# A change to a kernel

A Trainium2 kernel in Tile. Each change is traced through the code before it is run; then its result is given, and at the end why.

## The inputs

From the reference program:

~~~python
D_MODEL = 2048
BATCH = 1
SEQ = 256
DEPTH = 1
GDN_HEADS = D_MODEL // 256
GDN_HEAD_DIM = 128
GDN_WIDTH = GDN_HEADS * GDN_HEAD_DIM
CONV_WIDTH = 4
CHUNK = 64
DSA_HEADS = D_MODEL // 256
DSA_HEAD_DIM = 128
DSA_WIDTH = DSA_HEADS * DSA_HEAD_DIM
IDX_HEADS = D_MODEL // 256
IDX_HEAD_DIM = 64
TOPK_MAX = 256
Q_BLOCK = 128
REL_BUCKETS = 32
REL_MAX_DIST = 128
D_FF = -(-8 * D_MODEL // (3 * 256)) * 256
DEEPNORM_ALPHA = (2 * DEPTH) ** 0.25
DEEPNORM_BETA = (8 * DEPTH) ** -0.25
LN_EPS = 1e-5
RMS_EPS = 1e-6
SPLIT_SIZES = (
    3 * GDN_WIDTH,
    GDN_HEADS,
    GDN_HEADS,
    GDN_WIDTH,
    DSA_WIDTH, DSA_WIDTH, DSA_WIDTH,
    IDX_HEADS * IDX_HEAD_DIM,
    IDX_HEAD_DIM,
    IDX_HEADS,
    D_MODEL,
    D_MODEL,
)
D_IN = sum(SPLIT_SIZES)
kernel_name = 'hybrid_gdn_dsa_deepnorm_block'
_drawn_inputs = setup_inputs
def setup_inputs(seed: int = 0) -> dict:
    key = jax.random.key(seed)
    ks = jax.random.split(key, 16)
    f32 = jnp.float32
    def nrm(k, shape, scale):
        return jax.random.normal(k, shape, f32) * scale
    x = nrm(ks[0], (BATCH, SEQ, D_MODEL), 1.0)
    rel_bias = nrm(ks[1], (REL_BUCKETS, DSA_HEADS), 0.5)
    w_in = nrm(ks[2], (DEPTH, D_MODEL, D_IN), D_MODEL ** -0.5)
    conv_w = nrm(ks[3], (DEPTH, CONV_WIDTH, 3 * GDN_WIDTH), CONV_WIDTH ** -0.5)
    a_log = jnp.log(jax.random.uniform(ks[4], (DEPTH, GDN_HEADS), f32, 1.0, 16.0))
    dt = jnp.exp(jax.random.uniform(ks[5], (DEPTH, GDN_HEADS), f32, math.log(1e-3), math.log(1e-1)))
    dt_bias = dt + jnp.log(-jnp.expm1(-dt))
    gdn_norm_w = 1.0 + nrm(ks[6], (DEPTH, GDN_HEAD_DIM), 0.02)
    w_branch_a = nrm(ks[7], (DEPTH, GDN_WIDTH, D_MODEL), GDN_WIDTH ** -0.5)
    w_branch_b = nrm(ks[8], (DEPTH, DSA_WIDTH, D_MODEL), DSA_WIDTH ** -0.5)
    w_out = nrm(ks[9], (DEPTH, D_MODEL, D_MODEL), DEEPNORM_BETA * D_MODEL ** -0.5)
    ln1_g = 1.0 + nrm(ks[10], (DEPTH, D_MODEL), 0.02)
    ln1_b = nrm(ks[11], (DEPTH, D_MODEL), 0.02)
    w_ffn_in = nrm(ks[12], (DEPTH, D_MODEL, 2 * D_FF), D_MODEL ** -0.5)
    w_ffn_out = nrm(ks[13], (DEPTH, D_FF, D_MODEL), DEEPNORM_BETA * D_FF ** -0.5)
    ln2_g = 1.0 + nrm(ks[14], (DEPTH, D_MODEL), 0.02)
    ln2_b = nrm(ks[15], (DEPTH, D_MODEL), 0.02)
    return {'x': x, 'rel_bias': rel_bias, 'w_in': w_in, 'conv_w': conv_w, 'a_log': a_log,
            'dt_bias': dt_bias, 'gdn_norm_w': gdn_norm_w, 'w_branch_a': w_branch_a,
            'w_branch_b': w_branch_b, 'w_out': w_out, 'ln1_g': ln1_g, 'ln1_b': ln1_b,
            'w_ffn_in': w_ffn_in, 'w_ffn_out': w_ffn_out, 'ln2_g': ln2_g, 'ln2_b': ln2_b}
def setup_inputs(seed=0):
    import zlib
    import numpy as np
    out = dict(_drawn_inputs(seed))
    spreads = {}
    factors = {'gdn_norm_w': 23.3,
     'ln1_g': 2.751,
     'ln1_b': 2.789,
     'ln2_g': 21.509,
     'ln2_b': 21.274,
     'rel_bias': 6.121}
    for name, (base, spread) in spreads.items():
        noise = np.random.default_rng([zlib.crc32(name.encode()), seed]).standard_normal(out[name].shape)
        drawn = base * np.exp(spread * noise) if base else spread * noise
        out[name] = __import__('jax').numpy.asarray(drawn.astype(out[name].dtype))
    for name, factor in factors.items():
        out[name] = (out[name] * factor).astype(out[name].dtype)
    return out
~~~

## The kernel

This version passes the check below. Parts that the changes do not touch are left out, as marked.

~~~python
import math
from contextlib import ExitStack
import concourse.bass as bass
import concourse.tile as tile
from concourse import mybir
from concourse._compat import with_exitstack
F32 = mybir.dt.float32
F32R = mybir.dt.float32r
U32 = mybir.dt.uint32
AF = mybir.ActivationFunctionType
OP = mybir.AluOpType
AX = mybir.AxisListType
PSUM = bass.MemoryType.PSUM
DRAM = bass.MemoryType.DRAM
P = 128
S = 256
D = 2048
KT = D // P
H = 8
NTB = S // P
D_FF = 5632
FT = D_FF // P
ALPHA = 2.0 ** 0.25
LN_EPS = 1e-5
RMS_EPS = 1e-6
HD_SCALE = 128 ** -0.5
BIG = 1e30
TAKEN = -3e38
TOPK = 64
LEAD = 70
LN1_AHEAD = ((20, 20, 20), (38, 32, 22))
X1T_WAIT = ((5, 1, 1, 1), (6, 1, 2, 2))
# ... lines 33 to 42 stand in the diff
OUT_AT = (8, 9, 10)
LN2_LOAD = (5, 7, 9, 11)
FETCH = (6, 8, 11, 14, 15, 18)
HELD = 4
N_WARM = 9
C_ID, C_TRI, C_ONE, C_M1, C_M2, C_M3, C_LV, C_SH = 0, 128, 256, 384, 512, 640, 768, 960
C_N = 1088
@with_exitstack
def block_kernel(ctx: ExitStack, tc: tile.TileContext, xT, x, cpack, onehot, relb, convw, alog, dtb, gnw,
                 ws, wws, win, wz, wgt, wba, wbb, woa, wob, wfi, wfg, wfo, ln1g, ln1b, ln2g, ln2b, out):
    nc = tc.nc
    cst = ctx.enter_context(tc.tile_pool(name="cst", bufs=1, side="left"))
    wp = ctx.enter_context(tc.tile_pool(name="wp", bufs=4, side="left"))
    sm = ctx.enter_context(tc.tile_pool(name="sm", bufs=1, side="left"))
    acc = ctx.enter_context(tc.tile_pool(name="acc", bufs=4, space=PSUM))
    aux = ctx.enter_context(tc.tile_pool(name="aux", bufs=4, space=PSUM))
    dr = ctx.enter_context(tc.tile_pool(name="dr", bufs=1, space=DRAM))
    def ps_aux():
        return aux.tile([P, 512], F32, name="aux", tag="aux")
    def ps_acc():
# ... lines 63 to 65 left out
    def chunk(src, pool=None, lead=LEAD):
        n = src.shape[1]
        pool = pool or wp
        with tc.high_priority(offset=lead):
            raw = wp.tile([P, n], F32, name="raw", tag="raw")
            nc.sync.dma_start(raw, src)
            hi = pool.tile([P, n], F32R, name="hi", tag="hi")
            nc.scalar.copy(hi, raw)
            lo = pool.tile([P, n], F32R, name="lo", tag="lo")
            nc.vector.tensor_sub(lo, raw, hi.bitcast(F32))
        return hi, lo
# ... lines 77 to 79 left out
    def start(gen, at_once=False):
        chains.append([gen, clock[0] + (next(gen) if at_once else 0)])
# ... lines 82 to 96 left out
    def event(name):
        done[name] = clock[0]
# ... lines 99 to 101 left out
    def ws_mm(pss, hi, lo, k0, kn, rh, rl, ncol):
        per = hi.shape[1] // (ncol * P)
        hv = hi.rearrange("p (k c) -> p k c", k=per)
        lv = lo.rearrange("p (k c) -> p k c", k=per)
        for kk in range(per):
            k = k0 + kk
            for c in range(ncol):
                o = pss[c // 2][:, (c % 2) * S:(c % 2 + 1) * S]
# ... lines 110 to 116 left out
    def group_ws(srcs):
        pss = [ps_acc(), ps_acc()]
        for ci, src in enumerate(srcs):
            hi, lo = chunk(src)
            hv = hi.rearrange("p (k c) -> p k c", k=4)
            lv = lo.rearrange("p (k c) -> p k c", k=4)
            for kk in range(4):
# ... lines 124 to 128 left out
                for c in range(2):
                    nc.tensor.matmul(pss[c][:, :S], lv[:, kk, cs[c]], xh[:, k, :], start=False, stop=(k == KT - 1),
# ... lines 131 to 133 left out
    def join(dst, ps):
        t = p1.tile([P, S], F32, name="half2", tag="half2", bufs=2)
        nc.scalar.copy(t, ps[:, S:])
        nc.vector.tensor_add(dst, ps[:, :S], t)
    def xs_mm(ps, hi, lo, ci, n, lh, ll, tb):
        hv = hi.rearrange("p (k c) -> p k c", k=2)
        lv = lo.rearrange("p (k c) -> p k c", k=2)
# ... lines 141 to 147 left out
    def block_xs(srcs, lh, ll, ps=ps_acc):
        pss = [ps(), ps()]
        for ci, src in enumerate(srcs):
            hi, lo = chunk(src)
            for tb in range(NTB):
                xs_mm(pss[tb], hi, lo, ci, len(srcs), lh, ll, tb)
            tick()
        return pss
    def block_xs_stag(srcs, lh, ll, extra, after):
        pss = [ps_acc(), ps_acc()]
        n = len(srcs)
        held = []
        for ci, src in enumerate(srcs):
            hi, lo = chunk(src, extra if n - 8 <= ci < n - 4 else None)
            xs_mm(pss[0], hi, lo, ci, n, lh, ll, 0)
            if ci < n - 8:
                xs_mm(pss[1], hi, lo, ci, n, lh, ll, 1)
            else:
                held.append((ci, hi, lo))
            tick()
        after(0, pss[0])
        for ci, hi, lo in held:
            xs_mm(pss[1], hi, lo, ci, n, lh, ll, 1)
            tick()
        after(1, pss[1])
    def split(hi, lo, src):
        nc.scalar.copy(hi, src)
        nc.vector.tensor_sub(lo, src, hi.bitcast(F32))
    def bc(ap, shape):
        return ap.to_broadcast(shape)
    def mm3(o, sh, sl, hi, lo, first, last):
        nc.tensor.matmul(o, sh, hi, start=first, stop=False)
        nc.tensor.matmul(o, sh, lo, start=False, stop=False)
        nc.tensor.matmul(o, sl, hi, start=False, stop=last)
    def pair_chunks(src, q, pool=None):
        return [chunk(src[2 * q + j], pool) for j in range(2)]
    def plain(bank, cks, sh, sl, q, j, n, tb, last, first=False):
        k = 2 * q + (j + n) % 2
        ts = slice(tb * P, tb * P + P)
        hi, lo = cks[j]
        cs = slice(n * 512, (n + 1) * 512)
        mm3(bank[2 * tb + n], sh[:, k, ts], sl[:, k, ts], hi[:, cs], lo[:, cs], first and j == 0, last and j == 1)
    def plain_pair(bank, src, sh, sl, q, first, last):
        cks = pair_chunks(src, q)
        for j in range(2):
            for n in range(2):
# ... lines 194 to 223 stand in the diff
        mm3(bank[1], *form(3), *b22, False, False)
        mm3(bank[0], sh[:, kb, t0], sl[:, kb, t0], *b21, False, False)
        tick()
        mm3(wbank[3], *form(0), *t1, first, last)
        mm3(wbank[2], *form(2), *t3, first, last)
        mm3(wbank[1], *form(1), *t2, first, last)
        mm3(bank[2], sh[:, kb, t1s], sl[:, kb, t1s], *t4, False, False)
        tick()
    def forms(g, a1, a2, b1, b2):
        nc.vector.tensor_sub(g[0], a2, b2)
# ... lines 234 to 243 left out
    X2 = [xpool.tile([P, KT // 4, 2, S], F32R, name=f"X2_{i}") for i in range(4)]
    XH = [t[:, :, 0] for t in X2]
    XL = [t[:, :, 1] for t in X2]
    class KV:
        def __init__(self, tiles):
            self.t = tiles
# ... lines 250 to 253 left out
    rp = ctx.enter_context(tc.tile_pool(name="rp", bufs=1, side="left", reuse_waits="tile"))
    ph1 = ExitStack()
    p1 = ph1.enter_context(tc.tile_pool(name="p1", bufs=1, side="left"))
    def T(name, shape, dtype=F32, tag=None):
        return p1.tile(shape, dtype, name=name, tag=tag or name)
    s_kT, s_qT = (rp.tile([P, H, S], F32, name=n, tag=f"x1_{tb}") for tb, n in enumerate(("s_kT", "s_qT")))
    s_vT = T("s_vT", [P, H, S])
    s_rv = T("s_rv", [P, NTB, H, P])
    s_mn = T("s_mn", [P, NTB, H, P])
    s_u = T("s_u", [P, NTB * H, P])
    s_t = T("s_t", [P, NTB * H, P])
    s_in = T("s_in", [P, NTB, H, P])
    s_bm = T("s_bm", [P, H, S])
# ... lines 267 to 274 stand in the diff
    alog_t = T("alog", [P, H])
    dtb_t = T("dtb", [P, H])
    cw = T("cw", [P, 24, 4])
    gnw_t = T("gnw", [P, 1])
    oneh = s_e.rearrange("p a h d -> p (a h d)")
    def C(o, n=P, p=P):
        return cp[:p, o - P:o - P + n]
    def t16(name):
        return T(name, [P, NTB, H])
    bidx = [0]
# ... lines 285 to 293 left out
            start(chain(c, group_ws([wws[b, k] for k in range(4)]), ev if c else None, *args))
    def join_chain(c, pss, ev, dst, free=None):
        if free:
            yield free
        for i, ps in enumerate(pss):
            join(dst[:, c + i], ps)
        if ev:
            event(ev)
    def need(*names):
        for n in names:
# ... lines 304 to 311 stand in the diff
    nc.vector.memset(s_bm[:, 0], 0.0)
    a = ps_aux()
    for _ in range(N_WARM):
        nc.tensor.matmul(a[:, :P], s_bm[:, 0, :P], s_bm[:, 0, P:], start=True, stop=True)
    pk = ps_aux()
    pss = [ps_acc(), ps_acc()]
    srcs = w_in_block()
    for i in range(8):
        k0 = 2 * i
        parts = [srcs[i]] if i > 2 else [srcs[i][:, :512], srcs[i][:, 512:]]
        for j, src in enumerate(parts):
            k, n = k0 + j, 2 // len(parts)
# ... lines 324 to 326 left out
            hi, lo = chunk(src, lead=0)
            ws_mm(pss, hi, lo, k0 + j, KT, xh, xl, 4)
        if i % 2:
            ww = slice((i - 1) * 256, (i + 1) * 256)
            nc.sync.dma_start(wsr[:, ww], ws[i // 2])
            split(wsh[:, ww], wsl[:, ww], wsr[:, ww])
            ws_mm([pk], wsh[:, ww], wsl[:, ww], k0 - 2, KT, xh, xl, 1)
        if i == 5:
            nc.sync.dma_start(ident, cpack[:, C_ID:C_ID + P])
            nc.sync.dma_start(cp, cpack[:, P:])
            for dst, src in ((cw, convw), (alog_t, alog), (dtb_t, dtb), (oneh[:32, :384], onehot),
                             (oneh[:32, 384:392], relb), (gnw_t, gnw)):
                nc.sync.dma_start(dst, src)
    smT = T("smT", [P, S])
    nc.scalar.copy(smT, pk[:, :S])
    kiT = T("kiT", [P, S])
    smt = T("smt", [P, NTB, 24])
    tab = T("tab", [H, 384])
    d_tab = dr.tile([16, H, 384], F32, name="d_tab")
    gc, egc, beta = t16("gc"), t16("egc"), t16("beta")
    kd = T("kd", [P, H])
# ... lines 348 to 350 left out
    def rsqrt(dst, src, n):
        nc.gpsimd.tensor_tensor(dst, src, n, op=OP.pow)
    def taps(y, src, c):
        nc.scalar.activation(y, src, AF.Copy, scale=cw[:, c, 3:4])
        for j in (1, 2, 3):
            nc.vector.scalar_tensor_tensor(y[:, j:], src[:, :S - j], cw[:, c, 3 - j:4 - j], y[:, j:],
                                           op0=OP.mult, op1=OP.add)
    def conv_first(dst, pss):
        for i in range(4):
            taps(dst[:, i, :], pss[i // 2][:, (i % 2) * S:(i % 2 + 1) * S], 8 + i)
        nc.scalar.activation(dst[:, 0:4], dst[:, 0:4], AF.Silu)
    def conv_chain(c, pss, ev, dst, c0):
        pres = []
        for ps in pss:
            pre = p1.tile([P, S], F32, name="pre", tag="pre", bufs=2)
# ... lines 366 to 368 left out
        for i, pre in enumerate(pres):
            taps(dst[:, c + i, :], pre, c0 + c + i)
        yield 1
        nc.scalar.activation(dst[:, c:c + 2], dst[:, c:c + 2], AF.Silu)
        if ev:
            event(ev)
    def v4(a):
        return a.rearrange("p (h j) -> p h j", h=4)
    def quad(fn, ps=ps_aux):
# ... lines 378 to 381 left out
    def gates_chain():
        yield 1
        a = ps_aux()
        nc.tensor.matmul(a[:, :S], C(C_SH, P, 64), smT[0:64, :], start=True, stop=True)
        nc.vector.tensor_copy(kiT, a[:, :S])
        a = ps_aux()
        for tb in range(NTB):
            nc.tensor.transpose(a[:, tb * 24:(tb + 1) * 24], smT[64:88, tb * P:(tb + 1) * P], ident[64:88, 64:88])
        nc.vector.tensor_copy(smt.rearrange("p a b -> p (a b)"), a[:, :48])
        a = ps_aux()
        nc.tensor.matmul(a[:H, :384], oneh[:32, 384:392], oneh[:32, :384], start=True, stop=True)
        nc.scalar.copy(tab, a[:H, :384])
        nc.gpsimd.dma_start(d_tab.rearrange("r h x -> h r x"), bc(tab[:, None, :], [H, 16, 384]))
        u = t16("u")
        nc.vector.tensor_add(u, smt[:, :, 8:16], bc(dtb_t[:, None, :], [P, NTB, H]))
# ... lines 397 to 402 left out
        ea = T("ea", [P, H])
        nc.scalar.activation(ea, alog_t, AF.Exp)
        w1 = t16("w1")
        nc.vector.tensor_scalar(w1, eu, 1.0, None, op0=OP.add)
        dl = t16("dl")
        nc.vector.scalar_tensor_tensor(dl, w1, -1.0, eu, op0=OP.add, op1=OP.subtract)
# ... lines 409 to 415 left out
        nc.vector.scalar_tensor_tensor(sp, u, 0.0, lw, op0=OP.max, op1=OP.add)
        g = t16("g")
        nc.vector.scalar_tensor_tensor(g, sp, -1.0, bc(ea[:, None, :], [P, NTB, H]), op0=OP.mult, op1=OP.mult)
        nc.vector.tensor_scalar(eb, eb, 1.0, None, op0=OP.add)
        nc.vector.reciprocal(beta, eb)
        yield 5
        a = ps_aux()
# ... lines 423 to 425 left out
        a = ps_aux()
# ... lines 427 to 430 left out
        for tb in range(NTB):
            s_t4 = s_e[:, tb]
            for hh in range(2):
                hs = slice(hh * 4, hh * 4 + 4)
                a = quad(lambda o, i: nc.tensor.transpose(o, bc(gc[:, tb, hh * 4 + i:hh * 4 + i + 1], [P, P]), ident))
                nc.vector.tensor_tensor(s_t4[:, hs, :], v4(a), bc(gc[:, tb, hs, None], [P, 4, P]), op=OP.subtract)
            nc.vector.tensor_tensor(s_mn[:, tb], bc(C(C_M1)[:, None, :], [P, H, P]), s_t4, op=OP.subtract)
            nc.vector.tensor_tensor(s_in[:, tb], bc(C(C_M2)[:, None, :], [P, H, P]), s_t4, op=OP.add)
            nc.scalar.activation(s_mn[:, tb], s_mn[:, tb], AF.Exp)
            nc.scalar.activation(s_in[:, tb], s_in[:, tb], AF.Exp)
            yield 1
        nc.gpsimd.memset(s_u, 0.0)
        event("decay")
    def sumsq_q(h0):
# ... lines 445 to 447 left out
        for tb in range(NTB):
            a = quad(lambda o, i: nc.tensor.transpose(o, sq[:, i, tb * P:(tb + 1) * P], ident))
            nc.vector.tensor_reduce(ssq[:, tb, h0:h0 + 4, None], v4(a), axis=AX.X, op=OP.add)
# ... lines 451 to 454 left out
    def merge(b):
        n = P // (2 * b)
        hi = (64, P) if n == 1 else (0, P)
        w = 64 if n == 1 else 96
        uv = s_u.rearrange("p t (n two b) -> p t n two b", two=2, b=b)
        if n == 1:
            mp, up = mnv[:, :, 0:64], s_u[:, :, 0:64]
        else:
            mp = s_sq.rearrange("p (t c) -> p t c", c=64)
            up = s_e.rearrange("p a h d -> p (a h d)")[:, 0:1024].rearrange("p (t c) -> p t c", c=64)
            nc.scalar.copy(up.rearrange("p t (n b) -> p t n b", n=n), uv[:, :, :, 0, :])
        for q in range(2):
            a = ps_aux()
            for i in range(8):
                t = q * 8 + i
                nc.tensor.matmul(a[0:64, i * 64:(i + 1) * 64], mp[hi[0]:hi[1], t, :], uv[hi[0]:hi[1], t, :, 1, :],
                                 start=True, stop=True)
            dst = s_ak[0:64, q * 512:(q + 1) * 512]
            if q % 2:
                nc.vector.tensor_copy(dst, a[0:64])
            else:
                nc.scalar.copy(dst, a[0:64])
                yield 1
        for q in range(4):
            a = ps_aux()
            for i in range(4):
                nc.tensor.transpose(a[0:64, i * w:(i + 1) * w], up[0:w, q * 4 + i, :], ident[0:w, 0:w])
            dst = s_t[0:64, q * 4:q * 4 + 4, 0:w]
            src = a[0:64, 0:4 * w].rearrange("p (t d) -> p t d", t=4)
            if q % 2:
                nc.vector.tensor_copy(dst, src)
# ... lines 486 to 490 left out
        for q in range(2):
# ... lines 492 to 496 left out
            dst = uv[0:w, q * 8:q * 8 + 8, :, 1, :]
# ... lines 498 to 503 left out
    def key_chain():
# ... lines 505 to 508 left out
        for tb in range(NTB):
            for hh in range(2):
# ... lines 511 to 514 left out
                hs = slice(hh * 4, hh * 4 + 4)
# ... lines 516 to 519 left out
                nc.vector.tensor_scalar(ssk[:, tb, hs], ssk[:, tb, hs], RMS_EPS, None, op0=OP.add)
                nc.vector.reciprocal(rk2[:, tb, hs], ssk[:, tb, hs])
                nc.vector.scalar_tensor_tensor(nb[:, tb, hs], rk2[:, tb, hs], -1.0, beta[:, tb, hs],
# ... lines 523 to 529 left out
        nc.scalar.copy(s_sq.rearrange("p (t n b) -> p t n b", n=2, b=32),
                       mnv.rearrange("p t (n two b) -> p t n two b", two=2, b=32)[:, :, :, 0, :])
        nc.vector.tensor_mul(nbe, nb, egc)
        nc.gpsimd.tensor_mul(rkb, rk, beta)
        sef = s_e.rearrange("p a h d -> p (a h d)")
# ... lines 535 to 545 left out
        for i in range(1, 32):
            m, j = (i + 1) // 2, i + i % 2
            nc.vector.tensor_tensor(td[:, :m, :j], xd[:, :m, :j], bc(md[:, i:i + 1, :j], [P, m, j]), op=OP.mult)
            nc.vector.tensor_reduce(xd[:, :m, i:i + 1], td[:, :m, :j], axis=AX.X, op=OP.add)
# ... lines 550 to 552 left out
        for h in range(2):
            nc.scalar.dma_start(d_x.rearrange("b t (m two) j -> two (b t) m j", two=2)[h], xd[h * 64:h * 64 + 64])
        yield 2
        for b in range(4):
            nc.scalar.dma_start(s_u[b * 32:(b + 1) * 32, :, b * 32:(b + 1) * 32], d_x[b].rearrange("t c j -> c t j"))
        yield INV_WAIT
        yield "qc1s"
        yield from merge(32)
        yield from merge(64)
        event("inv")
    def query_chain():
        yield "qc0"
        yield 3
        yield from sumsq_q(0)
        yield "qc1"
        yield 3
        yield from sumsq_q(4)
        event("qc1s")
        nc.vector.tensor_scalar(ssq, ssq, RMS_EPS, None, op0=OP.add)
# ... lines 572 to 575 left out
        for tb in range(NTB):
            for hh in range(2):
# ... lines 578 to 580 left out
                iv = s_in[:, tb, hh * 4:hh * 4 + 4]
                nc.vector.tensor_mul(iv, v4(a), iv)
                yield 1
        event("intra")
    vn = s_e
# ... lines 586 to 594 left out
    def value_chain():
        for h0, ev in ((0, "vc0"), (4, "vc1")):
            yield ev
            yield VT_WAIT
            for tb in range(NTB):
                a = quad(lambda o, i: nc.tensor.transpose(o, s_vT[:, h0 + i, tb * P:(tb + 1) * P], ident))
                nc.vector.tensor_mul(s_rv[:, tb, h0:h0 + 4], v4(a), bc(rkb[:, tb, h0:h0 + 4, None], [P, 4, P]))
        event("vt")
# ... lines 603 to 605 left out
        for a, hs in heads4(lambda o, h: nc.tensor.transpose(o, s_kT[:, h, 0:P], ident)):
            nc.vector.tensor_mul(kdec[:, hs], a, bc(kd[:, hs, None], [P, 4, P]))
        for a, hs in heads4(lambda o, h: mm1(o, s_u[:, h, :], s_rv[:, 0, h, :])):
            nc.scalar.copy(vn[:, 0, hs], a)
        yield 2
        for a, hs in heads4(lambda o, h: mm1(o, kdec[:, h, :], vn[:, 0, h, :])):
            nc.scalar.copy(st[:, hs], a)
        yield 1
        for a, hs in heads4(lambda o, h: mm1(o, s_in[:, 0, h, :], vn[:, 0, h, :])):
            nc.scalar.copy(so[:, 0, hs], a)
        yield 1
        for a, hs in heads4(lambda o, h: mm1(o, s_kT[:, h, P:], st[:, h, :])):
            for i in range(4):
                h = hs.start + i
                nc.vector.scalar_tensor_tensor(s_rv[:, 1, h], a[:, i], nbe[:, 1, h:h + 1], s_rv[:, 1, h],
                                               op0=OP.mult, op1=OP.add)
        yield 1
        for a, hs in heads4(lambda o, h: mm1(o, s_qT[:, h, P:], st[:, h, :])):
            nc.vector.tensor_mul(so[:, 1, hs], a, bc(egc[:, 1, hs, None], [P, 4, P]))
        yield 1
        for a, hs in heads4(lambda o, h: mm1(o, s_u[:, H + h, :], s_rv[:, 1, h, :])):
            nc.scalar.copy(vn[:, 1, hs], a)
        event("v1")
        yield 2
        for a, hs in heads4(lambda o, h: mm1(o, s_in[:, 1, h, :], vn[:, 1, h, :])):
            nc.vector.tensor_add(so[:, 1, hs], a, so[:, 1, hs])
        for tb in range(NTB):
            sqo = vn[:, tb]
            nc.scalar.activation(sqo, so[:, tb], AF.Square)
            nc.vector.tensor_reduce(fo[:, tb, :, None], sqo, axis=AX.X, op=OP.add)
        nc.vector.scalar_tensor_tensor(fo, fo, 1.0 / P, rq2, op0=OP.mult, op1=OP.mult)
        nc.vector.tensor_scalar(fo, fo, RMS_EPS, None, op0=OP.add)
        rsqrt(fo, fo, half)
        nc.gpsimd.tensor_mul(fo, fo, rq)
        event("o")
    qiT = s_bm[:, 0:4]
    am = {}
    def index_chain():
        yield "qi"
        yield 1
        for tb in range(NTB):
            ns = P * (tb + 1)
            nh = 512 // ns
            sc = T(f"sc{tb}", [P, ns])
            for g0 in range(0, H, 2 * nh):
                pair = [ps_aux(), ps_aux()]
# ... lines 652 to 656 left out
                for odd in range(2):
                    rel = p1.tile([P, 512], F32, name="rel", tag="rel", bufs=2)
                    nc.scalar.activation(rel, pair[odd], AF.Relu)
                    for i in range(nh):
# ... lines 661 to 665 left out
                        else:
                            nc.vector.scalar_tensor_tensor(sc, r, wcol, sc, op0=OP.mult, op1=OP.add)
                yield 2
            nc.vector.tensor_add(sc[:, ns - P:], sc[:, ns - P:], C(C_M3))
            wk = T(f"wk{tb}", [P, ns])
            m8 = T(f"m8{tb}", [P, 8])
# ... lines 672 to 676 left out
            nc.vector.tensor_scalar(wk, wk, 0.5 * TAKEN, -BIG, op0=OP.is_gt, op1=OP.mult)
            nc.vector.tensor_add(wk[:, ns - P:], wk[:, ns - P:], C(C_M3))
            am[tb] = wk
        for b in range(8):
            nc.gpsimd.dma_start(s_bm[b * 16:(b + 1) * 16],
                                bass.AP(tensor=d_tab.tensor, offset=d_tab.offset + 127 - 16 * b,
                                        ap=[[H * 384 - 1, 16], [384, H], [1, S]]))
        event("mask")
    qbT = s_vT
    vb = s_u.rearrange("p (a h) d -> p a (h d)", a=NTB)
# ... lines 687 to 692 stand in the diff
        yield "o"
        yield 1
        for tb in range(NTB):
            ns = P * (tb + 1)
            nh = 512 // ns
            L = lg[tb]
            nc.gpsimd.tensor_tensor(L, s_bm[:, :, S - ns:], bc(am[tb][:, None, :], [P, H, ns]), op=OP.add)
            for g0 in range(0, H, nh):
                a = ps_aux()
                for i in range(nh):
# ... lines 703 to 705 left out
                nc.vector.scalar_tensor_tensor(lv, a.rearrange("p (h t) -> p h t", h=nh), HD_SCALE, lv,
                                               op0=OP.mult, op1=OP.add)
                if g0 + nh == 4:
                    yield 1
            mx = T(f"mx{tb}", [P, H])
            nc.vector.tensor_reduce(mx[:, :, None], L, axis=AX.X, op=OP.max, negate=True)
            sume = T(f"sume{tb}", [P, H])
# ... lines 713 to 718 left out
        event("lg")
        yield 4
        for a, hs in heads4(lambda o, h: nc.tensor.transpose(o, lg[0][:, h, :], ident)):
            nc.scalar.copy(pt0[:, hs], a)
        yield 1
        for q in range(4):
            a = quad(lambda o, i: nc.tensor.transpose(o, lg[1][:, q * 2 + i // 2, (i % 2) * P:(i % 2 + 1) * P], ident))
            dst = pt1[:, q * 4:q * 4 + 4].rearrange("p h d -> p (h d)")
            if q % 2:
                nc.vector.tensor_copy(dst, a)
            else:
                nc.scalar.copy(dst, a)
# ... lines 731 to 737 stand in the diff
                    h = hh * 4 + i
                    for kb in range(tb + 1):
                        nc.tensor.matmul(o, vb[:, kb, h * P:(h + 1) * P], pt0[:, h] if tb == 0 else pt1[:, h * 2 + kb],
                                         start=(kb == 0), stop=(kb == tb))
                a = quad(pv)
                hs = slice(hh * 4, hh * 4 + 4)
                split(oh_[:, hs, tb * P:(tb + 1) * P], ol_[:, hs, tb * P:(tb + 1) * P], v4(a))
            yield 1
        event("ob")
    zt = s_rv.rearrange("p a h d -> p a (h d)")
    def out_gate_chain():
        yield "z"
        nc.scalar.activation(s_rv, s_rv, AF.Silu)
        for tb in range(NTB):
            for h in range(H):
                nc.vector.scalar_tensor_tensor(so[:, tb, h], so[:, tb, h], fo[:, tb, h:h + 1], s_rv[:, tb, h],
                                               op0=OP.mult, op1=OP.mult)
# ... lines 755 to 764 stand in the diff
        event("oa")
    for ch in (gates_chain, key_chain, query_chain, value_chain, index_chain, attend_chain, out_gate_chain):
        start(ch())
    conv_first(s_kT, pss)
    event("kc0")
    for dst, h0, c0, ev in ((s_kT, 4, 12, "kc1"), (s_qT, 0, 0, "qc0"), (s_qT, 4, 4, "qc1"),
                            (s_vT, 0, 16, "vc0"), (s_vT, 4, 20, "vc1")):
        groups(conv_chain, ev, dst[:, h0:h0 + 4], c0)
    groups(join_chain, "qi", qiT)
    def token_block(dst, j, *free):
        pss = block_xs(w_in_block(), xh, xl)
        need(*free)
        for tb, ps in enumerate(pss):
            nc.scalar.copy(dst[:, tb, j * 512:(j + 1) * 512], ps)
    groups(join_chain, None, qbT[:, :4], "vt")
    groups(join_chain, None, qbT[:, 4:])
# ... lines 781 to 806 stand in the diff
        ks = slice(2 * q % 4, 2 * q % 4 + 2)
        nc.vector.tensor_add(x32, XH[q // 2][:, ks].bitcast(F32), XL[q // 2][:, ks].bitcast(F32))
        forms([g[:, j] for j in range(4)], x32[:, 0, :P], x32[:, 0, P:], x32[:, 1, :P], x32[:, 1, P:])
        split(*dst, g)
    def sums_chain(v, wbank):
        p1_, n6, n7, n5 = wbank
        nc.scalar.copy(v[0], p1_)
        nc.scalar.copy(v[2], n6)
        nc.vector.tensor_sub(v[2], v[2], p1_)
        nc.vector.tensor_add(v[1], n5, v[2])
# ... lines 817 to 825 stand in the diff
                at[q]()
            if q in sevens:
# ... lines 828 to 853 stand in the diff
        a = quad(lambda o, i: nc.tensor.transpose(o, src[tb][:, (j * 4 + i) * P:(j * 4 + i + 1) * P], ident))
        split(XH[j][:, :, tb * P:(tb + 1) * P], XL[j][:, :, tb * P:(tb + 1) * P], v4(a))
    def merged_chain(j):
        yield 1 if j < 3 else 2
        for tb in range(NTB):
            with tc.high_priority(offset=LEAD):
                transposed_split(ga, j, tb)
            yield 1
        if 2 * j in OQ:
# ... lines 863 to 895 stand in the diff
                nc.vector.tensor_add(gv, gv, gb[tb][:, js])
        start(merged_chain(j))
    x1 = [None, None]
    stats = {}
    def out_block(tb, g, n):
        j = 2 * g + n
        return x1[tb][:, j * 512:(j + 1) * 512]
    def seven_chain(g, wbank, m):
        p1_, n6, n7, n5 = wbank
        v11, v12, v21, v22 = (out_block(tb, g, n) for tb in range(NTB) for n in range(2))
        def scaled(v, other, op=OP.add):
            nc.vector.scalar_tensor_tensor(v, v, ALPHA, other, op0=OP.mult, op1=op)
        nc.scalar.copy(m, n6)
# ... lines 909 to 917 left out
        scaled(v21, m, OP.subtract)
# ... lines 919 to 925 left out
    def load_x():
        for tb in range(NTB):
            x1[tb] = rp.tile([P, D], F32, name=f"x1_{tb}", tag=f"x1_{tb}")
            nc.gpsimd.dma_start(x1[tb], x[:, tb, :])
    bank = x_group(woa, OQ, ps_acc, ps_aux, gates_form, home,
                   lambda wbank: seven_chain(0, wbank, mnv.rearrange("p t d -> p (t d)")[:, 1024:1536]), {2: load_x})
    finish()
    for tb in range(NTB):
        for n in range(2):
            add_out(tb, 0, n, bank[2 * tb + n])
    ph1.close()
    d_x1 = dr.tile([NTB, P, D], F32, name="d_x1")
# ... lines 938 to 940 left out
    def h_tile(pool, i):
        hH[i], hL[i] = (pool.tile([P, 4, S], F32R, name=f"{hl}{i}", tag=f"{hl}{i}") for hl in ("hH", "hL"))
    d_h = dr.tile([FT // 4, 2, P, 1024], F32, name="d_h")
    def passing():
        return [hp_.tile([P, 4, S], F32R, name="pass", tag=f"{hl}0") for hl in ("hH", "hL")]
    def put_out(i, hl):
        for j, t in enumerate(hl):
# ... lines 948 to 959 left out
    def ln_load(pool, gsrc, bsrc):
        gt = pool.tile([P, D], F32, name="lng")
        bt = pool.tile([P, D], F32, name="lnb")
        nc.gpsimd.dma_start(gt, bass.AP(tensor=gsrc.tensor, offset=gsrc.offset, ap=[[0, P], [1, D]]))
        nc.gpsimd.dma_start(bt, bass.AP(tensor=bsrc.tensor, offset=bsrc.offset, ap=[[0, P], [1, D]]))
        return gt, bt
    def add_res(tb, j, ps):
        v = x1[tb][:, j * 512:(j + 1) * 512]
        nc.vector.scalar_tensor_tensor(v, v, ALPHA, ps, op0=OP.mult, op1=OP.add)
        nc.vector.bn_stats(stats[tb][:, j, :], v)
    def ln(tb, gt, bt, after, ahead=(0, 0, 0)):
        def first(j):
            v = x1[tb][:, j * 512:(j + 1) * 512]
            nc.vector.scalar_tensor_tensor(v, v, mv[:, 0:1], gt[:, j * 512:(j + 1) * 512],
                                           op0=OP.subtract, op1=OP.mult)
        def second(j):
            v = x1[tb][:, j * 512:(j + 1) * 512]
            nc.vector.scalar_tensor_tensor(v, v, rs, bt[:, j * 512:(j + 1) * 512], op0=OP.mult, op1=OP.add)
            after(j, v)
        with tc.high_priority(offset=ahead[0]):
# ... lines 980 to 982 left out
            nc.vector.tensor_scalar(ve, mv[:, 1:2], LN_EPS, None, op0=OP.add)
            rs = sm.tile([P, 1], F32, name="rs", tag="rs", bufs=2)
            rsqrt(rs, ve, hv)
            first(0)
        with tc.high_priority(offset=ahead[1]):
            second(0)
        with tc.high_priority(offset=ahead[2]):
            for j in (1, 2, 3):
                first(j)
                second(j)
    g1, b1 = ln_load(gp, ln1g, ln1b)
    for tb, ps in enumerate(block_xs([wob[0, i] for i in range(8)], xh, xl, ps_aux)):
        add_res(tb, 2, ps)
    def x1T_chain(tb):
        for j in range(4):
            yield X1T_WAIT[tb][j]
            with tc.high_priority(offset=3 * LEAD):
                transposed_split(x1, j, tb)
        if tb:
            event("x1")
    def wo_last(tb, ps):
        ahead = LN1_AHEAD[tb]
        with tc.high_priority(offset=ahead[0]):
# ... lines 1006 to 1010 left out
    for tag, shape, dtype, n in (("v", [P, 512], F32, 4), ("fg", [P, 2, 4, P], F32, 1),
                                 ("gs", [P, 2, 2, 4, P], F32R, 1)):
        fp.tile(shape, dtype, name=tag, tag=tag, bufs=n)
    def fv():
        return fp.tile([P, 512], F32, name="v", tag="v", bufs=4)
    def gated(tb, ps):
        pv = ps.rearrange("p (f two c) -> p f two c", two=2, c=P)
# ... lines 1018 to 1031 left out
    block_xs_stag([wfi[0, k] for k in range(8)], xh, xl, ex,
                  lambda tb, ps: start(h_chain(0, tb, gated(tb, ps), ps_aux)))
# ... lines 1034 to 1038 left out
    for tag, dtype, i in (("wraw", F32, 7), ("wt", F32, 8), ("thi", F32R, 9), ("tlo", F32R, 10)):
        f_home[tag] = [0, [hp2.tile([P, 1024], dtype, name=f"f_{tag}", tag=f"{hl}{i}") for hl in ("hH", "hL")]]
# ... lines 1041 to 1045 left out
    def f_forms_chain():
        yield "x1"
        for tb in range(NTB):
            yield 2
            nc.sync.dma_start(d_x1[tb], x1[tb])
        t = [rp.tile([P, 2, 2, 4, P], F32R, name="f_form", tag=f"x1_{tb}") for tb in range(NTB)]
        for i, q in enumerate((4, 2, 6)):
            yield 1
            f_form[q] = t[i // 2][:, i % 2, 0], t[i // 2][:, i % 2, 1]
            x_form(q, f_form[q], fv(), fv())
    start(f_forms_chain())
    for tb, ps in enumerate(block_xs([wfi[1, k] for k in range(8)], xh, xl)):
        start(h_chain(1, tb, gated(tb, ps), ps_acc))
    d_g = dr.tile([len(WALL), P, 1024], F32, name="d_g")
    def hidden_chain(i, bank, v, std):
        for tb in range(NTB):
            g, u = v[2 * tb:2 * tb + 2]
            nc.vector.tensor_tensor(g, bank[2 * tb], g, op=OP.subtract if tb else OP.add)
            nc.scalar.activation(g, g, AF.Silu)
            nc.vector.tensor_add(u, bank[2 * tb + 1], u)
        for tb in range(NTB):
# ... lines 1067 to 1072 left out
        with tc.high_priority(offset=LEAD // 2):
            for tb in range(NTB):
                nc.scalar.copy(hq[tb], a[tb])
        at = OUT_AT[i - 1] if i < 3 else i - 3
# ... lines 1077 to 1079 left out
        for tb in range(NTB):
# ... lines 1081 to 1084 left out
        ps = [p for p in (2 * at, 2 * at + 1) if p in WALL]
# ... lines 1086 to 1098 left out
    for i in range(1, NG + 1):
        std, shared = (ps_aux, ps_acc) if i % 2 else (ps_acc, ps_aux)
        sums = []
        def places():
            sums.extend(fv() for _ in range(4))
            return sums
        bank = x_group(wfg[i - 1], FQ[i - 1], std, shared, f_form, fhome, lambda wbank: sums_chain(places(), wbank))
        if i == NG:
            h_tile(hp2, 7)
        start(hidden_chain(i, bank, sums, std), at_once=True)
# ... lines 1109 to 1111 left out
        return wq.tile([P, 1024], F32 if tag in ("wt", "wraw") else F32R, name=tag, tag=tag,
                       bufs=2 if tag in ("wt", "wraw") else 3)
# ... lines 1114 to 1119 left out
    def group(g, ps_std, ps_w, n):
        nonlocal wq, mp_
        bank = [ps_std() for _ in range(4)]
        for q in range(n):
# ... lines 1124 to 1134 left out
            if q == WQ[g][0]:
                wbank = [ps_w() for _ in range(4)]
# ... lines 1137 to 1153 left out
        src = (ln2g, ln2b)[i // 2]
        ln2_t.append(hp_.tile([P, 1024], F32, name=f"ln2_{i}", tag=("hH0", "hL0", "hH1", "hL1")[i]))
        nc.gpsimd.dma_start(ln2_t[i], bass.AP(tensor=src.tensor, offset=src.offset + i % 2 * 1024, ap=[[0, P], [1, 1024]]))
    bank = group(0, ps_aux, ps_acc, FT // 2)
    assert not chains
    for tb in range(NTB):
        for n in range(2):
            add_out(tb, 0, n, bank[2 * tb + n])
    bank = group(1, ps_acc, ps_aux, FT // 2 - HELD)
    wqs.close()
    ex2 = fh.enter_context(tc.tile_pool(name="ex2", bufs=4, side="left", reuse_waits="tile"))
    held = []
# ... lines 1166 to 1193 left out
def _consts():
# ... lines 1195 to 1214 left out
    oh = (np.arange(32)[:, None] == bucket[None, :]).astype(np.float32)
    return c, oh
def _arrays(i):
# ... lines 1218 to 1243 left out
    c, oh = _consts()
# ... lines 1245 to 1260 left out
        "wba": tiled(np.asarray(i["w_branch_a"])[0], 2),
        "wbb": tiled(np.asarray(i["w_branch_b"])[0], 2),
# ... lines 1263 to 1287 left out
~~~

## The check

Each version is built for the chip and then run in the instruction-level simulator with its race detector on. The run must end, and the outputs must be finite and agree with the reference within bounds. A version can fail by a data race, a semaphore race, a deadlock, NaN or inf, wrong values, a read of memory that it has not written, or a refusal by the build. The simulator fills memory that was never written with NaN and refuses most reads of bytes that still belong to an earlier tile. Tile gives a tile its slot at its first write; tiles of one tag take their slots in the order in which the code first writes them, while other ready work may be reordered; a deadlock over slots is found when the kernel is built. The race detector takes semaphore waits and drains, with what follows from them, as order. Queue order serves between TensorE's matmuls and transposes, except in the row-tile case below; on another engine it does not order a compute instruction's write after an earlier compute instruction's read, whatever the distance. It also counts as data races, when nothing orders them, two engines on one PSUM bank and 32-partition quadrant, reads included; two matmuls from different row tiles of one tiling mode into one bank and quadrant; and two Pool instructions in which different Q7 cores both read or both write the same 16 partitions, the cores being counted from each operand's start partition. A wait on an engine's compute instruction covers its earlier compute instructions. Most reads of SBUF or PSUM bytes last written under another tensor's name are refused, padding included.

## Change 1, to the kernel above

~~~diff
--- before.py
+++ after.py
@@ -33,10 +33,10 @@
 INV_WAIT = 6
 VT_WAIT = 6
 WQ = ((3, 5, 7, 9, 10, 12, 13, 16, 17, 19), (3, 5, 7, 8, 10, 12, 13, 16))
-GQ = ((2, 4, 6),) * 2 + ((0, 2, 4, 6),) * 2
-GO = (range(8),) * 2 + ((1, 3, 2, 4, 5, 0, 6, 7), (1, 0, 3, 2, 5, 4, 6, 7))
+GQ = ((2, 4, 6), (2, 4, 6), (0, 2, 4, 6), (2, 4, 6))
+GO = (range(8), range(8), (1, 3, 2, 4, 5, 6, 0, 7), range(8))
 ZQ = (2, 4, 6)
-ZO = (0, 1, 3, 5, 2, 4, 6, 7)
+ZO = (0, 1, 3, 2, 4, 5, 6, 7)
 OQ = (2, 4, 6)
 WALL = sorted({*WQ[0], *WQ[1]})
 FQ = ((4, 6), *[(2, 4, 6)] * 9)
@@ -194,30 +194,55 @@
                 for tb in range(NTB):
                     plain(bank, cks, sh, sl, q, j, n, tb, last, first)
             tick()
-    def seven_pair(bank, wbank, src, sh, sl, q, form, home, first, last):
-        with tc.high_priority(offset=LEAD):
-            ra = home("wraw")
-            nc.sync.dma_start(ra, src[2 * q])
-            rb = wp.tile([P, 1024], F32, name="raw", tag="raw")
-            nc.sync.dma_start(rb, src[2 * q + 1])
+    def hl_parts(v, hi, lo):
+        nc.scalar.copy(hi, v)
+        nc.vector.tensor_sub(lo, v, hi.bitcast(F32))
+        return [(hi[:, i:i + 512], lo[:, i:i + 512]) for i in range(0, v.shape[1], 512)]
+    def sum13(t, ra, rb):
+        nc.vector.tensor_tensor(t.rearrange("p (a n) -> p a n", a=2), ra.rearrange("p (a n) -> p a n", a=2),
+                                bc(rb[:, None, 512:], [P, 2, 512]), op=OP.add)
+    def sum24(t, t13, ra, rb):
+        nc.vector.tensor_add(t[:, :512], t13[:, :512], ra[:, 512:])
+        nc.vector.tensor_add(t[:, 512:], t[:, :512], rb[:, :512])
+    def early_sums(src, q, home, ready):
+        ra, rb = home("wraw"), home("wraw")
+        nc.sync.dma_start(ra, src[2 * q])
+        nc.sync.dma_start(rb, src[2 * q + 1])
+        yield 2
+        t13, t24 = home("wt"), home("wt")
+        sum13(t13, ra, rb)
+        yield 1
+        sum24(t24, t13, ra, rb)
+        yield 1
+        t1, t3 = hl_parts(t13, home("thi"), home("tlo"))
+        yield 1
+        t2, t4 = hl_parts(t24, home("thi"), home("tlo"))
+        ready[q] = t1, t2, t3, t4
+    def seven_pair(bank, wbank, src, sh, sl, q, form, home, first, last, ready={}):
+        if q in ready:
+            t1, t2, t3, t4 = ready.pop(q)
+            (hi, lo), (hi1, lo1) = chunk(src[2 * q]), chunk(src[2 * q + 1][:, :512])
+            b11, b22 = ((hi[:, i:i + 512], lo[:, i:i + 512]) for i in (0, 512))
+            b21 = hi1, lo1
             form = form(q)
-            def parts(v, hi, lo):
-                nc.scalar.copy(hi, v)
-                nc.vector.tensor_sub(lo, v, hi.bitcast(F32))
-                return [(hi[:, i:i + 512], lo[:, i:i + 512]) for i in range(0, v.shape[1], 512)]
-            def chunk_parts(v):
-                n = v.shape[1]
-                return parts(v, *(wp.tile([P, n], F32R, name=t, tag=t) for t in ("hi", "lo")))
-            b11, b22 = chunk_parts(ra)
-            b21, = chunk_parts(rb[:, :512])
-            t13 = home("wt")
-            nc.vector.tensor_tensor(t13.rearrange("p (a n) -> p a n", a=2), ra.rearrange("p (a n) -> p a n", a=2),
-                                    bc(rb[:, None, 512:], [P, 2, 512]), op=OP.add)
-            t24 = home("wt")
-            nc.vector.tensor_add(t24[:, :512], t13[:, :512], ra[:, 512:])
-            nc.vector.tensor_add(t24[:, 512:], t24[:, :512], rb[:, :512])
-            t1, t3 = parts(t13, home("thi"), home("tlo"))
-            t2, t4 = parts(t24, home("thi"), home("tlo"))
+        else:
+            with tc.high_priority(offset=LEAD):
+                ra = home("wraw")
+                nc.sync.dma_start(ra, src[2 * q])
+                rb = wp.tile([P, 1024], F32, name="raw", tag="raw")
+                nc.sync.dma_start(rb, src[2 * q + 1])
+                form = form(q)
+                def chunk_parts(v):
+                    n = v.shape[1]
+                    return hl_parts(v, *(wp.tile([P, n], F32R, name=t, tag=t) for t in ("hi", "lo")))
+                b11, b22 = chunk_parts(ra)
+                b21, = chunk_parts(rb[:, :512])
+                t13 = home("wt")
+                sum13(t13, ra, rb)
+                t24 = home("wt")
+                sum24(t24, t13, ra, rb)
+                t1, t3 = hl_parts(t13, home("thi"), home("tlo"))
+                t2, t4 = hl_parts(t24, home("thi"), home("tlo"))
         ka, kb = 2 * q, 2 * q + 1
         t0, t1s = slice(0, P), slice(P, S)
         mm3(wbank[0], sh[:, ka, t0], sl[:, ka, t0], *b11, first, last)
@@ -267,8 +292,7 @@
     s_e = T("s_e", [P, 2, H, P])
     s_ak = T("s_ak", [P, 1024])
     s_sq = T("s_sq", [P, 1024])
-    oh_ = T("oh_", [P, H, S], F32R)
-    ol_ = T("ol_", [P, H, S], F32R)
+    first_ = [T(n, [P, H * S], F32R, tag=t) for n, t in (("wsh", "oh_"), ("wsl", "ol_"))]
     mnv = s_mn.rearrange("p a h d -> p (a h) d")
     kbv = s_t.rearrange("p (h t) d -> p h (t d)", h=H)
     cp = T("cp", [P, C_N - P])
@@ -304,8 +328,7 @@
             assert n in done, n
     xraw = [s_vT, s_rv.rearrange("p a h d -> p (a h) d").rearrange("p (k two) d -> p k (two d)", two=2)]
     wsr = s_mn.rearrange("p a h d -> p (a h d)")
-    wsh = oh_.rearrange("p h t -> p (h t)")
-    wsl = ol_.rearrange("p h t -> p (h t)")
+    wsh, wsl = first_
     warm = sm.tile([P, 1], F32, name="warm")
     nc.vector.memset(warm, 0.0)
     nc.scalar.copy(warm, warm)
@@ -687,6 +710,7 @@
     pt0 = s_e[:, 1]
     pt1 = s_in.rearrange("p a h d -> p (a h) d")
     lg = {0: s_e[:, 0], 1: s_bm}
+    out_hl = []
     def attend_chain():
         yield "kb"
         yield "mask"
@@ -731,7 +755,9 @@
             if q == 1:
                 yield 1
         yield "vb"
-        yield 2
+        yield "zready"
+        out_hl.extend(T(n, [P, H, S], F32R) for n in ("oh_", "ol_"))
+        oh_, ol_ = out_hl
         for tb in range(NTB):
             for hh in range(2):
                 def pv(o, i):
@@ -755,10 +781,10 @@
                 if h % 4 == 3:
                     yield 2
         yield "bb"
-        yield 2
+        yield 1
         for tb in range(NTB):
             for a, hs in heads4(lambda o, h: nc.tensor.transpose(o, so[:, tb, h, :], ident)):
-                oh, ol = (t[:, hs, tb * P:(tb + 1) * P] for t in (oh_, ol_))
+                oh, ol = (t[:, hs, tb * P:(tb + 1) * P] for t in out_hl)
                 nc.scalar.activation(oh, a, AF.Copy, scale=gnw_t[:, 0:1])
                 nc.vector.scalar_tensor_tensor(ol, a, gnw_t[:, 0:1], oh.bitcast(F32), op0=OP.mult, op1=OP.subtract)
             yield 1
@@ -781,26 +807,54 @@
     groups(join_chain, None, kbv[:, :4], "inv")
     groups(join_chain, "kb", kbv[:, 4:], "inv")
     gates_home, gates_form = {}, {}
-    def rows_buffers():
-        for tag, dtype, old in (("wraw", F32, "s_vT"), ("wt", F32, "s_t")):
-            gates_home[tag] = [0, T("z_" + tag, [P, 2, 1024], dtype, tag=old)]
-        for i, tag in enumerate(("thi", "tlo")):
-            gates_home[tag] = [0, rp.tile([P, 2, 1024], F32R, name="z_" + tag, tag=f"x1_{i}")]
+    def halves(*tiles):
+        return [0, [t[:, i] for t in tiles for i in range(2)]]
+    def two(name, dtype, old):
+        return T(name, [P, 2, 1024], dtype, tag=old)
+    def z_chain():
+        yield "v1"
+        yield 1
+        t0 = [rp.tile([P, 2, 1024], F32R, name=f"z_t{i}", tag=f"x1_{i}") for i in range(2)]
+        wt = two("z_wt", F32, "ol_")
+        gates_home.update(wraw=halves(two("z_wraw", F32, "oh_")), wt=halves(wt), thi=halves(t0[0]), tlo=halves(t0[1]))
         for q, old in ((4, "s_ak"), (6, "s_sq")):
             t = T(f"g_form{q}", [P, 2, 4, P], F32R, tag=old)
             gates_form[q] = t[:, 0], t[:, 1]
         gates_form[2] = [p1.tile([P, 4, P], F32R, name="g_form2", tag="rel", bufs=2) for _ in range(2)]
+        yield from early_sums(wz, ZQ[0], home, z_ready)
+        yield 1
+        x_form(ZQ[0], gates_form[ZQ[0]], wt[:, 0, :512], wt[:, 0, 512:])
+        yield "lg"
+        t1 = two("z_t2", F32R, "s_vT"), two("z_t3", F32R, "s_t")
+        for tag, *t in zip(("thi", "tlo"), t0, t1):
+            gates_home[tag] = halves(*t)
+            gates_home[tag][0] = 2
+        yield from early_sums(wz, ZQ[1], home, z_ready)
+        for q in ZQ[1:]:
+            yield 1
+            x_form(q, gates_form[q], wt[:, 0, :512], wt[:, 0, 512:])
+        event("zready")
+    def raw_buffers():
+        need("ob", "zready")
+        for tag, old in (("wraw", "s_e"), ("wt", "s_bm")):
+            gates_home[tag] = halves(two("g_" + tag, F32, old))
     def gates_buffers():
-        for tag, dtype, old in (("wraw", F32, "s_e"), ("wt", F32, "s_bm"), ("thi", F32R, "s_in"), ("tlo", F32R, "s_u")):
-            gates_home[tag] = [0, T("g_" + tag, [P, 2, 1024], dtype, tag=old)]
+        for i, (tag, old) in enumerate((("thi", "s_in"), ("tlo", "s_u"))):
+            t = rp.tile([P, 2, 1024], F32R, name="g2_" + tag, tag=f"x1_{i}")
+            gates_home[tag] = halves(two("g_" + tag, F32R, old), t)
     def home(tag):
         e = gates_home[tag]
         e[0] += 1
-        return e[1][:, e[0] % 2]
-    def forms_chain(qs, room):
+        return e[1][(e[0] - 1) % len(e[1])]
+    def late_form(q):
+        t = T(f"g_form{q}", [P, 2, 4, P], F32R, tag="s_rv")
+        gates_form[q] = t[:, 0], t[:, 1]
+        room = gates_home["wt"][1][0]
+        x_form(q, gates_form[q], room[:, :512], room[:, 512:])
+    def ga_chain(src, qs):
         for q in qs:
-            yield 1
-            x_form(q, gates_form[q], room[:, :512], room[:, 512:])
+            yield from early_sums(src, q, home, ga_ready)
+        event("gaready")
     def x_form(q, dst, x32, g):
         x32 = x32.rearrange("p (k t) -> p k t", k=2)
         g = g.rearrange("p (i t) -> p i t", i=4)
@@ -817,9 +871,8 @@
         yield 1
         nc.vector.tensor_add(v[2], v[2], n7)
         nc.vector.tensor_add(v[3], n5, v[2])
-    def x_group(src, sevens, std, shared, form_of, home, sums, at={}, order=range(KT // 2)):
+    def x_group(src, sevens, std, shared, form_of, home, sums, at={}, order=range(KT // 2), ready={}):
         bank = [std() for _ in range(4)]
-        bank[1], bank[2] = bank[2], bank[1]
         sevens = [q for q in order if q in sevens]
         for q in order:
             if q in at:
@@ -828,26 +881,32 @@
                 if q == sevens[0]:
                     wbank = [shared() for _ in range(4)]
                 seven_pair(bank, wbank, src, xh, xl, q, lambda q: lambda f: [t[:, f] for t in form_of[q]], home,
-                           q == sevens[0], q == sevens[-1])
+                           q == sevens[0], q == sevens[-1], ready)
                 if q == sevens[-1]:
                     start(sums(wbank))
             else:
                 plain_pair(bank, src, xh, xl, q, q == order[0], q == order[-1])
         return bank
+    def z_group():
+        v = [zt[:, tb, n * 512:(n + 1) * 512] for tb in range(NTB) for n in range(2)]
+        bank = x_group(wz, ZQ, ps_acc, ps_aux, gates_form, home, lambda wbank: sums_chain(v, wbank),
+                       {ZQ[0]: raw_buffers}, ZO, z_ready)
+        for j in range(4):
+            nc.vector.tensor_tensor(v[j], bank[j], v[j], op=OP.subtract if j == 2 else OP.add)
     def gate_group(dst, i):
         c0 = i % 2 * 1024
-        v = [dst[tb][:, c0 + n * 512:c0 + n * 512 + 512] for tb in range(NTB) for n in range(2)]
+        v = []
+        def places():
+            d = dst()
+            v.extend(d[tb][:, c0 + n * 512:c0 + n * 512 + 512] for tb in range(NTB) for n in range(2))
+            return v
         std, shared = (ps_aux, ps_acc) if i in (0, 3) else (ps_acc, ps_aux)
-        bank = x_group(wgt[i], GQ[i], std, shared, gates_form, home, lambda wbank: sums_chain(v, wbank), order=GO[i])
+        at = {GO[i][2]: lambda: need("oa", "gaready")} if i == 2 else {}
+        bank = x_group(wgt[i], GQ[i], std, shared, gates_form, home, lambda wbank: sums_chain(places(), wbank), at,
+                       GO[i], ga_ready if i == 2 else {})
         for j in range(4):
             nc.vector.tensor_tensor(v[j], bank[j], v[j], op=OP.subtract if j == 2 else OP.add)
             nc.scalar.activation(v[j], v[j], AF.Sigmoid)
-    def z_group():
-        v = [zt[:, tb, n * 512:(n + 1) * 512] for tb in range(NTB) for n in range(2)]
-        bank = x_group(wz, ZQ, ps_acc, ps_aux, gates_form, home, lambda wbank: sums_chain(v, wbank),
-                       {ZQ[0]: lambda: need("ob")}, ZO)
-        for j in range(4):
-            nc.vector.tensor_tensor(v[j], bank[j], v[j], op=OP.subtract if j == 2 else OP.add)
     def rows(t):
         return t.rearrange("p h t -> p (h t)")
     def transposed_split(src, j, tb):
@@ -863,33 +922,45 @@
             yield 1
             room = s_mn.rearrange("p a h d -> p (a h d)")
             x_form(2 * j, gates_form[2 * j], room[:, :512], room[:, 512:1024])
+    g_rows = {}
+    def gb_rows():
+        if "b" not in g_rows:
+            g_rows["b"] = [T(f"gb{tb}", [P, D], tag=t) for tb, t in enumerate(("s_vT", "s_t"))]
+        return g_rows["b"]
+    def ga_rows():
+        if "a" not in g_rows:
+            for tag in ("thi", "tlo"):
+                gates_home[tag] = [0, gates_home[tag][1][:2]]
+            g_rows["a"] = [rp.tile([P, D], F32, name=f"ga{tb}", tag=f"x1_{tb}") for tb in range(NTB)]
+        return g_rows["a"]
+    z_ready, ga_ready = {}, {}
+    start(z_chain())
     token_block(vb, 0, "v1")
     token_block(vb, 1)
     event("vb")
     need("lg", "o", "mask")
-    rows_buffers()
-    start(forms_chain(ZQ, gates_home["wt"][1][:, 0]))
     z_group()
     event("z")
-    gb = [T(f"gb{tb}", [P, D], tag=t) for tb, t in enumerate(("s_vT", "s_t"))]
     gates_buffers()
     for i in range(2):
-        gate_group(gb, i)
-    ga = [rp.tile([P, D], F32, name=f"ga{tb}", tag=f"x1_{tb}") for tb in range(NTB)]
-    late = T("g_form0", [P, 2, 4, P], F32R, tag="s_rv")
-    gates_form[0] = late[:, 0], late[:, 1]
-    start(forms_chain((0,), gates_home["wt"][1][:, 0]))
+        gate_group(gb_rows, i)
+    gb = gb_rows()
+    for tag in ("thi", "tlo"):
+        gates_home[tag][0] = 0
+    late_form(0)
+    start(ga_chain(wgt[2], (2, 4)))
     for j in range(4):
         js = slice(j * 512, (j + 1) * 512)
-        for tb, ps in enumerate(block_xs([wbb[j, k] for k in range(4)], oh_, ol_, ps_acc if j == 2 else ps_aux)):
+        for tb, ps in enumerate(block_xs([wbb[j, k] for k in range(4)], *out_hl, ps_acc if j == 2 else ps_aux)):
             nc.vector.tensor_mul(gb[tb][:, js], ps, gb[tb][:, js])
     event("bb")
     for i in range(2):
-        gate_group(ga, 2 + i)
+        gate_group(ga_rows, 2 + i)
+    ga = ga_rows()
     need("oa")
     for j in range(4):
         js = slice(j * 512, (j + 1) * 512)
-        for tb, ps in enumerate(block_xs([wba[j, k] for k in range(4)], oh_, ol_, ps_aux if j == 3 else ps_acc)):
+        for tb, ps in enumerate(block_xs([wba[j, k] for k in range(4)], *out_hl, ps_aux if j == 3 else ps_acc)):
             gv = ga[tb][:, js]
             with tc.high_priority(offset=LEAD if j == 3 else 0):
                 nc.vector.tensor_mul(gv, ps, gv)
~~~

### Trace

1. Diff inventory.
- Constants: `GQ[3]` loses q=0; `GO[2]`, `GO[3]` and `ZO` are reordered.
- `seven_pair` gains a `ready` path. New helpers are `hl_parts`, `sum13`, `sum24` and `early_sums`.
- `oh_`/`ol_` tiles become `wsh`/`wsl` first, under the same tags. `z_wraw`/`z_wt` follow, then new `oh_`/`ol_` tiles in `attend_chain`.
- `attend_chain` waits for "zready". `out_gate_chain` waits 1 tick after "bb", not 2, and uses `out_hl`.
- `rows_buffers` and `forms_chain` go. `z_chain`, `raw_buffers`, `late_form` and `ga_chain` come. `gates_buffers` and `home` change to lists of halves.
- `x_group` drops the bank swap. `gate_group` takes its destination lazily.

2. Operands of the `ready` path. `plain` uses `k = 2 * q + (j + n) % 2`, so chunk 2q holds b11 | b22 and chunk 2q+1 holds b21 | b12. The new path takes `b11, b22` from columns 0 and 512 of chunk 2q, and `b21` from `src[2 * q + 1][:, :512]`. `sum13` adds rb[512:] (b12) to both halves of ra. `sum24` computes t13[:512] + ra[512:], then adds rb[:512]. These are the removed formulas, so the values hold.

3. Do all q use the same layout, now that `GQ` and `ZO` move? In the printed code one `plain` serves every non-seven pair, and `seven_pair` reads the same two chunks. Moving q=0 of group 3 to the plain path needs no other data. In `GO[2]`, `sevens` is (2, 4, 6, 0), so `first` falls on 2 and `last` on 0. `wbank` is made at q=2. `plain_pair` starts on `order[0]` = 1 and stops on 7.

4. Bank swap removed. Without it `plain` touches bank[0], bank[2], bank[1], bank[3] (n outer, tb inner). Four tiles of a four-buffer tag take one slot each, and consumers index by 2*tb+n. Only which tile stands at bank[1] and bank[2] changes, and Tile follows tiles. Closed.

5. Who still uses the slots `z_chain` takes after "v1"?
- x1_0 and x1_1 hold `s_kT`/`s_qT`. Their last printed reads, `mm1(o, s_kT[:, h, P:], ...)` and `mm1(o, s_qT[:, h, P:], ...)`, are traced before `event("v1")`; the reads for intra come earlier.
- Tags `oh_`/`ol_` hold `wsh`/`wsl`, which serve only the opening block.
- `s_ak`/`s_sq` are used in `merge`. The homes of `st`, `kdec` and `so` are left out. `st` and `kdec` are last read before "v1"; `so` is 8 KiB per partition and does not fit a 4 KiB tag.

6. `g_form2` takes both "rel" buffers. Would a later `rel` wait on a `g_form2` that lives into the gate groups? `index_chain` starts at "qi" and its printed yields before the last `rel` come to about 7 ticks. "qi" is followed by qb and kb groups before `start(z_chain())`, and `x_form(2)` comes at least 6 ticks after that. All `rel` tiles are traced earlier; some top-k lines are unseen, but any yields in them do not plausibly reach so far.

7. After "lg", `z_t2` takes `s_vT` and `z_t3` takes `s_t`. `qbT` is `s_vT` and `kbv` is `s_t`; the logits that read them precede `event("lg")`. `thi` counter by hand: q=2 takes slots 0, 1 of t0. The list becomes four long with the counter at 2, so q=4 takes 2, 3 of t1. At q=6 the counter is 4, giving slots 0, 1, whose q=2 matmuls are traced already. Tile orders that rewrite.

8. `oh_` reuse. `z_wraw` and `z_wt` are last touched by the second `early_sums` and the last `x_form`, both before `event("zready")`. `attend_chain` makes the new tiles after "zready". The split writes all 8 heads for both token blocks, so every byte is written under the new name before `block_xs(..., *out_hl)` reads it. A possible stale use through `gates_home["wraw"]` is cut off: `raw_buffers` replaces it before the first non-ready seven pair.

9. `raw_buffers` puts wraw in `s_e` and wt in `s_bm`. Those hold `pt0`, `lg[0]` and `lg[1]`, all read before "ob", and `need("ob", "zready")` stands in front. `gates_buffers` after z takes `s_in` (`pt1`), `s_u` (`vb`) and x1_0/x1_1 (z t0), whose readers are all traced.

10. Can that `need` assertion fail? At `ZQ[0]`, pairs 0, 1 and 3 have given 6 ticks after "vb". If "zready" is past, the "ob" code needs two or three. "zready" is about 7 to 8 ticks behind "lg", whose exact tick hangs on left-out yields. "lg" follows "v1" by a few ticks, and two token blocks of 8 ticks each precede "vb". This likely holds, though it is not proven on the printed lines.

11. `need("oa", "gaready")` at `GO[2][2]`: two plain pairs give 4 ticks after "bb". The chain yields 1, does tb 0, yields 1, does tb 1, yields 1, then events "oa". Three to four ticks fit, and the shortened `yield 1` matches. `ga_chain` has eight one-or-two-tick yields, about 10 ticks, against the 16 of the four bb blocks.

12. ga stage slots. The counter is zeroed: q=2 takes 0, 1, q=4 takes 2, 3, q=6 takes 0, 1, q=0 takes 2, 3, the latter inside x1_0/x1_1. `ga_rows` runs when `sums(wbank)` is called, after the last `seven_pair` of q=0 is traced, so `ga` waits for those matmuls and the home shrinks to two. The first `ga` writer needs `wbank`, which depends on nothing from `ga`, so no cycle forms. Group 3 and `woa` use `s_in`/`s_u` only. `load_x` follows `ga`'s readers.

13. `late_form` puts form 0 in `s_rv`. `zt` is read by `out_gate_chain` about 8 ticks after "z", while two gate groups lie between. Its scratch is `s_bm`, written by the `tensor_add` and `forms` first. `gb_rows` in `s_vT`/`s_t` comes at group 0's last seven, after z_t2/z_t3's readers.

14. PSUM pressure. `z_group`'s `wbank` takes four aux tiles after "ob", and the next chain user of aux waits for "bb". In group 2 `wbank` takes aux after "oa". No open holder is left behind. SBUF sizes match tag for tag (8 KiB, 4 KiB, 2 KiB), so the pools do not grow. New vector and scalar operands and DMA destinations are all SBUF tiles, with F32R outputs from copy or subtract, as `parts` did before.

15. Weighing. No certain fault follows from the printed lines. The riskiest access is the new `oh_`/`ol_` tenancy, closed by `yield "zready"` before `out_hl.extend`. What remains is a build assertion over tick counts in steps 10 and 11, which in step 10 rests on left-out yields. The forecast is a pass, with a build refusal as the main alternative.

Verdict before the run: it passes the check (chance of passing: 77 in 100).

### Result

The version passed the check. It also gave the right result on a Trainium2 chip.

## Why change 1 passed

A near version deadlocked:

~~~text
DeadlockException: Deadlock detected!
Tile oh__3713 (needed by I-3720, InstTensorCopy from kernel.py::174) is waiting for a slot of tag 'oh_' (without tag= or offset=, a tile's tag is its name) of pool 'p1' (bufs=1); all of that tag's slots are held by z_wraw_3300.
Tile aux_3806 (needed by I-3822, InstMatmult from kernel.py::179) is waiting for a slot of tag 'aux' (without tag= or offset=, a tile's tag is its name) of pool 'aux' (bufs=4); all of that tag's slots are held by aux_3715, aux_3722, aux_3748, aux_3759.
[cut]
~~~

From that version to this one:

~~~diff
--- before.py
+++ after.py
@@ -756,5 +756,5 @@
                 yield 1
         yield "vb"
-        yield 1
+        yield "zready"
         out_hl.extend(T(n, [P, H, S], F32R) for n in ("oh_", "ol_"))
         oh_, ol_ = out_hl
@@ -835,7 +835,9 @@
             x_form(q, gates_form[q], wt[:, 0, :512], wt[:, 0, 512:])
         event("zready")
-    def gates_buffers():
+    def raw_buffers():
+        need("ob", "zready")
         for tag, old in (("wraw", "s_e"), ("wt", "s_bm")):
             gates_home[tag] = halves(two("g_" + tag, F32, old))
+    def gates_buffers():
         for i, (tag, old) in enumerate((("thi", "s_in"), ("tlo", "s_u"))):
             t = rp.tile([P, 2, 1024], F32R, name="g2_" + tag, tag=f"x1_{i}")
@@ -889,5 +891,5 @@
         v = [zt[:, tb, n * 512:(n + 1) * 512] for tb in range(NTB) for n in range(2)]
         bank = x_group(wz, ZQ, ps_acc, ps_aux, gates_form, home, lambda wbank: sums_chain(v, wbank),
-                       {ZQ[0]: lambda: need("ob", "zready")}, ZO, z_ready)
+                       {ZQ[0]: raw_buffers}, ZO, z_ready)
         for j in range(4):
             nc.vector.tensor_tensor(v[j], bank[j], v[j], op=OP.subtract if j == 2 else OP.add)
~~~

The riskiest place is tag `oh_`, one slot shared in turn by `wsh`, `z_wraw` and the final `oh_`. It holds because `yield "zready"` delays the `oh_` tile until both `early_sums` of `z_chain` are traced, and because `raw_buffers`, run at `ZQ[0]`, moves `wraw` and `wt` to `s_e` and `s_bm`. Pair q=6 of `z_group`, the only pair of `ZQ` not made early, therefore no longer touches `z_wraw`.

In the near version `gates_buffers` ran only after `z_group`, so q=6 still fetched into `z_wraw` although `oh_` had been traced at the `pv` splits. The message shows the `InstTensorCopy` of `kernel.py::174` (the copy in `split`) waiting for the slot held by `z_wraw_3300`. It also shows a matmul of `kernel.py::179` (the first in `mm3`) waiting for `aux`, likely `wbank`; the four holders are likely the four `pv` tiles, which those splits must read.

How the cycle closes is not printed. It may run through `wp`, with four buffers of `hi`: pairs 2 and 4 take two each, and the full chunk of each is read by a matmul into `wbank`, while the half chunk `b21` is read only by those into `bank[0]`. If pairs 5 and 6 are held up behind these, `z_wraw` is not released.

The deciding rule, from the message and Tile's slot rule: with `bufs=1`, a tile waits until every access of its tag's earlier holder is done.

The trace in hindsight. Step 8 decided it: it named both `zready` and the cut-off by `raw_buffers` "before the first non-ready seven pair", the lines that differ from the near version.

Step 6, "about 7 ticks", is false: the printed yields before the last `rel` are 1, 2 and 2, so 5. Step 14, "SBUF sizes match tag for tag", is false: `g_form0` is 2·4·128·4 = 4 KiB under `s_rv` of 8 KiB; the pool still does not grow.

Step 10 leaned on left-out yields. The passed build settles the `need` assertions of steps 10 and 11, and the order over `rel` caused no deadlock.

To carry over. When staging buffers borrow a single-slot tag that a later tile takes back, check that every `home(...)` call made after the new tile is first written, including those of pairs not staged early, points elsewhere.
